# A change to a kernel

A Trainium2 kernel in raw Bass. Each change is traced through the code before it is run; then its result is given, and at the end why.

## The inputs

From the reference program:

~~~python
D_MODEL = 1024
BATCH = 1
SEQ = 256
DEPTH = 2
HEAD_DIM = 64
ROT_DIM = HEAD_DIM // 4
ROPE_THETA = 500000.0
A_HEADS = D_MODEL // HEAD_DIM
A_KV_HEADS = 4
A_GROUP = A_HEADS // A_KV_HEADS
CMP_BLOCK = 32
CMP_STRIDE = 16
CMP_HID = 256
SLC_BLOCK = 64
N_SEL = 16
NSA_WIN = 512
Q_BLOCK = 128
A_Q = A_HEADS * HEAD_DIM
A_KV = A_KV_HEADS * HEAD_DIM
A_SPLITS = tuple(A_Q + i * A_KV for i in range(7))
A_IN = A_Q + 6 * A_KV + 3 * A_HEADS
B_HEADS = D_MODEL // HEAD_DIM
B_KV_HEADS = 2
B_GROUP = B_HEADS // B_KV_HEADS
SWA_WIN = 128
SWA_BLOCK = 128
B_Q = B_HEADS * HEAD_DIM
B_KV = B_KV_HEADS * HEAD_DIM
D_FF = 2816
N_EXPERTS = 8
TOP_K = 2
D_FF_EXPERT = 3584
MOE_BLOCK = 128
N_A_LAYERS = DEPTH // 2
N_B_LAYERS = DEPTH - N_A_LAYERS
N_DENSE = (DEPTH + 1) // 2
N_MOE = DEPTH // 2
ALPHA = (2 * DEPTH) ** 0.25
BETA = (8 * DEPTH) ** -0.25
LN_EPS = 1e-5
NEG = -1e30
FORCE = 1e9
kernel_name = "yoco_nsa_swa_sink_moe_deepnorm"
_drawn_inputs = setup_inputs
def setup_inputs(seed: int = 0) -> dict:
    key = jax.random.key(seed)
    ks = jax.random.split(key, 20)
    f32 = jnp.float32
    nrm = lambda k, shape, s: jax.random.normal(k, shape, f32) * s
    return {
        "x": nrm(ks[0], (BATCH, SEQ, D_MODEL), 1.0),
        "positions": jnp.arange(SEQ, dtype=jnp.int32)[None, :] + jax.random.randint(ks[1], (BATCH, 1), 0, 4096, dtype=jnp.int32),
        "w_in_a": nrm(ks[2], (N_A_LAYERS, D_MODEL, A_IN), D_MODEL ** -0.5),
        "w_out_a": nrm(ks[3], (N_A_LAYERS, A_Q, D_MODEL), BETA * A_Q ** -0.5),
        "cmp_pos": nrm(ks[4], (N_A_LAYERS, 2, CMP_BLOCK, HEAD_DIM), 0.1),
        "cmp_w1": nrm(ks[5], (N_A_LAYERS, 2, CMP_BLOCK * HEAD_DIM, CMP_HID), (CMP_BLOCK * HEAD_DIM) ** -0.5),
        "cmp_w2": nrm(ks[6], (N_A_LAYERS, 2, CMP_HID, HEAD_DIM), CMP_HID ** -0.5),
        "w_kv_shared": nrm(ks[7], (D_MODEL, 2 * B_KV), D_MODEL ** -0.5),
        "w_q_b": nrm(ks[8], (N_B_LAYERS, D_MODEL, B_Q), D_MODEL ** -0.5),
        "w_out_b": nrm(ks[9], (N_B_LAYERS, B_Q, D_MODEL), BETA * B_Q ** -0.5),
        "sinks_b": nrm(ks[10], (N_B_LAYERS, B_HEADS), 0.5),
        "ln_g": 1.0 + nrm(ks[11], (DEPTH, 2, D_MODEL), 0.02),
        "ln_b": nrm(ks[12], (DEPTH, 2, D_MODEL), 0.02),
        "dense_w_in": nrm(ks[13], (N_DENSE, D_MODEL, 2 * D_FF), D_MODEL ** -0.5),
        "dense_w_out": nrm(ks[14], (N_DENSE, D_FF, D_MODEL), BETA * D_FF ** -0.5),
        "moe_router": nrm(ks[15], (N_MOE, D_MODEL, N_EXPERTS), D_MODEL ** -0.5),
        "moe_w_in": nrm(ks[16], (N_MOE, N_EXPERTS, D_MODEL, 2 * D_FF_EXPERT), D_MODEL ** -0.5),
        "moe_w_out": nrm(ks[17], (N_MOE, N_EXPERTS, D_FF_EXPERT, D_MODEL), BETA * D_FF_EXPERT ** -0.5),
    }
def setup_inputs(seed=0):
    import zlib
    import numpy as np
    out = dict(_drawn_inputs(seed))
    spreads = {}
    factors = {'cmp_pos': 3.519, 'sinks_b': 8.0}
    for name, (base, spread) in spreads.items():
        noise = np.random.default_rng([zlib.crc32(name.encode()), seed]).standard_normal(out[name].shape)
        drawn = base * np.exp(spread * noise) if base else spread * noise
        out[name] = __import__('jax').numpy.asarray(drawn.astype(out[name].dtype))
    for name, factor in factors.items():
        out[name] = (out[name] * factor).astype(out[name].dtype)
    return out
~~~

## The kernel

This version passes the check below. Parts that the changes do not touch are left out, as marked.

~~~python
from contextlib import ExitStack
import concourse.bass as bass
from concourse import mybir
from concourse.bass import ds
F32 = mybir.dt.float32
F32R = mybir.dt.float32r
BF16 = mybir.dt.bfloat16
I32 = mybir.dt.int32
ALU = mybir.AluOpType
ACT = mybir.ActivationFunctionType
X = mybir.AxisListType.X
P = 128
SEQ, D, HD = 256, 1024, 64
NT = SEQ // P
DC = D // P
ROT = HD // 4
ROPE_THETA = 500000.0
A_IN, A_KV = 2608, 256
CMP_STRIDE, CMP_HID = 16, 256
# ... lines 20 to 28 left out
UNIT = 2048
RING = 7
SPLITS = 3
# ... lines 32 to 44 left out
AT = {}
# ... lines 46 to 75 left out
def attention_jobs(branches):
    jobs = []
    for pb in range(2):
        for b in range(2):
            for tt in range(NT):
                mine = []
                for br in branches:
                    if br == "cmp" or tt == 0:
                        mine.append((br, pb, b, tt, 0, 4, P))
                    else:
# ... lines 86 to 92 stand in the diff
PROJ_B = [(k, n, tt, w) for n, (k, w) in enumerate([("kv", 256), ("qb0", 512), ("qb1", 512)]) for tt in range(NT)]
# ... lines 94 to 100 stand in the diff
    with ctx:
        def sb(name, shape, dt=F32):
            return ctx.enter_context(nc.sbuf_tensor(name, shape, dt))
# ... lines 104 to 106 left out
        identb = sb("identb", [P, P], BF16)
# ... lines 108 to 125 left out
        w2 = sb("w2", [P, 2, 2, 2, HD])
# ... lines 127 to 149 left out
        base = [-(-nc.sbuf_base // 64) * 64]
# ... lines 151 to 170 left out
        def room(at, *shape, of=None):
            n = 1
            for x_ in shape:
                n *= x_
            v = (arena if of is None else of)[:, at:at + n]
            names = "abcd"[:len(shape)]
            if len(shape) > 1:
                v = v.rearrange(f"p ({' '.join(names)}) -> p {' '.join(names)}", **dict(zip(names[1:], shape[1:])))
            return v
        qT = room(0, 8, SEQ)
        qrT = room(2048, 8, SEQ)
        ksT = room(4096, 2, SEQ)
        kwT = room(4608, 2, SEQ)
        kcT = room(5120, P)
        vs = room(5248, NT, 256)
        vw = room(5760, NT, 256)
        vc = room(6272, P)
        stage = room(6400, 2, 1024)
        kcvT = room(8448, 2, 4, SEQ)
        cmp_in = room(10496, 2, CMP_PAIRS, 64)
        hid = room(8448, 2, CMP_HID)
        hidT = room(8960, 2, 2, P)
        ex = room(8448, 3, 512)
        pT = room(9984, 2, 512)
        actTh = room(0, FF // P, SEQ, of=arena_r)
        actTl = room(5632, FF // P, SEQ, of=arena_r)
        silu = room(11264, 2, 512)
        xgTh = room(0, DC, P, of=arena_r)
# ... lines 199 to 208 left out
        bank = [ctx.enter_context(nc.psum_tensor(f"bank{i}", [P, 512], F32)) for i in range(8)]
# ... lines 210 to 223 left out
        turned = sem("turned")
        moved_a = sem("moved_a")
        moved_v = sem("moved_v")
# ... lines 227 to 230 left out
        staged_v = sem("staged_v")
# ... lines 232 to 234 left out
        cmp_act = sem("cmp_act")
        cmp_kv = sem("cmp_kv")
        kc_ready = sem("kc_ready")
        vc_ready = sem("vc_ready")
        scored = sem("scored")
        shifted = sem("shifted")
# ... lines 241 to 277 left out
        e_added = sem("e_added")
        done = sem("done")
# ... lines 280 to 286 stand in the diff
        out_a = w_out_a[0].rearrange("(a b r d) n -> b d a r n", a=2, b=2, r=4, d=HD)
        out_b = w_out_b[0].rearrange("(b r d) n -> b d r n", b=2, r=8, d=HD)
        def start_item(sp, n):
            kind, c, k = ITEMS[n]
            sig = landed[n % RING]
            slot = ring[:, n % RING, :]
            def rows(count):
                return slot[:, 0:UNIT if count is None else count]
            if kind == "in_a":
                w = min(512, A_IN - 512 * c)
                depth = 4 if w == 512 else DC
                sp.dma_start(slot[:, 0:depth * w].rearrange("p (c n) -> p c n", c=depth),
                             in_a[:, 4 * k:4 * k + depth, 512 * c:512 * c + w]).then_inc(sig, 32)
            elif kind == "cmp":
                sp.dma_start(slot.rearrange("p (j n) -> p j n", j=8),
                             cmp_w1[0, c].rearrange("(j p) n -> p j n", p=P)[:, 8 * k:8 * k + 8, :]).then_inc(sig, 32)
            elif kind in ("out_a", "out_b"):
                for b in range(2):
                    dst = slot[b * HD:(b + 1) * HD, :].rearrange("p (r n) -> p r n", r=4)
                    cols = slice(512 * c, 512 * c + 512)
                    src = out_a[b, :, k, :, cols] if kind == "out_a" else out_b[b, :, 4 * k:4 * k + 4, cols]
                    sp.dma_start(dst, src).then_inc(sig, 16)
            elif kind == "dense_in":
                at = k * FF + 256 * c
                sp.dma_start(slot.rearrange("p (c n) -> p c n", c=DC), d_in[:, :, at:at + 256]).then_inc(sig, 32)
            elif kind == "dense_out":
                sp.dma_start(slot.rearrange("p (c n) -> p c n", c=2), d_out[:, 2 * k:2 * k + 2, :]).then_inc(sig, 32)
# ... lines 314 to 321 stand in the diff
        def slot_of(n):
            return slot_at[n % RING if n < N_FIRST else SLOT[n - N_FIRST]]
# ... lines 324 to 329 left out
        def moved(eng, n):
            if n >= 0:
                mine = [m for m in range(n + 1) if MOVER[m] == MOVER[n]]
                eng.wait_ge(moved_v if MOVER[n] == "v" else moved_a, len(mine))
        T_X = 0
        T_A = T_X + 4
        first_a = [T_A + sum(TURNS[p[0]] for p in PROJ_A[:j]) for j in range(len(PROJ_A) + 1)]
        T_HID = first_a[-1]
        T_JA = T_HID + 1
        T_H1 = T_JA + len(JOBS_A)
        T_H2 = T_H1 + 4
        T_B = T_H2 + 4
        first_b = [T_B + sum(TURNS[p[0]] for p in PROJ_B[:j]) for j in range(len(PROJ_B) + 1)]
        T_JB = first_b[-1]
# ... lines 344 to 350 stand in the diff
        block = ctx.enter_context(nc.Block())
        @block.sync
        def _(sp):
            sp.wait_ge(x_landed, 16)
            for n in range(N_FIRST):
                if n >= RING:
                    sp.wait_ge(split, n - RING + 1)
                start_item(sp, n)
            def expert_item(i, k, expert, first=False):
# ... lines 360 to 362 left out
                if not first or before >= 0:
                    sp.wait_ge(split, N_FIRST + before + 1 + PER_EXPERT * i)
                elif s < RING:
                    sp.wait_ge(split, max(n for n in range(N_FIRST) if n % RING == s) + 1)
# ... lines 367 to 370 left out
                if kind == "o":
                    src = e_out[ds(expert, 1), :, 4 * f + 2 * half:4 * f + 2 * half + 2, :]
# ... lines 373 to 435 left out
        def _(act_e):
# ... lines 437 to 452 left out
            def split_weights(upto):
                for n in range(n_round[0], upto):
                    if n < N_FIRST:
                        act_e.wait_ge(landed[n % RING], 32 * (n // RING + 1))
                    else:
                        expert_landed(act_e, 0, n - N_FIRST)
                    if n >= SPLITS:
                        act_e.wait_ge(used, n - SPLITS + 1)
                    size = size_of(n)
                    act_e.activation(wh[:, n % SPLITS, 0:size], slot_of(n)[:, 0:size], ACT.Copy).then_inc(rounded, 1)
                n_round[0] = max(n_round[0], upto)
            def turn_h(first, tt):
                for q in range(2):
                    n = 2 * tt + q
                    act_e.wait_ge(turned, first + n + 1)
# ... lines 468 to 476 left out
            act_e.wait_ge(small_landed, 16 * 7)
            act_e.activation(routerh[:, :, :], router[:, :, :], ACT.Copy).then_inc(router_high, 1)
            def stage_part(j, proj, base, nturn, last):
                kind, _, tt, w = proj[j]
                act_e.wait_ge(used, last[j // NT] + 1)
                src = bank[j % 4]
                s = stage[:, j % 2, :]
                if j >= 2:
                    act_e.wait_ge(turned, nturn[j - 1])
                if kind == "cmpkv":
                    act_e.activation(s.rearrange("p (g a d) -> p g a d", g=8, a=2)[:, :, 0, :],
                                     src[:, :].rearrange("p (g d) -> p g d", g=8), ACT.Copy).then_inc(staged_a, 1)
                elif kind in ("slckv", "winkv", "kv"):
                    nk = w // 2
                    v = vw if kind == "winkv" else vs
                    act_e.activation(v[:, tt, 0:nk], src[:, nk:w], ACT.Copy)
                    act_e.activation(s[:, 0:nk].rearrange("p (g d) -> p g d", d=HD)[:, :, ROT:],
                                     src[:, 0:nk].rearrange("p (g d) -> p g d", d=HD)[:, :, ROT:], ACT.Copy)\
                         .then_inc(staged_a, 1)
                elif kind == "gate":
                    act_e.activation(gates[:, tt, :], src[:, 0:48], ACT.Sigmoid).then_inc(staged_a, 1)
                elif kind in ("q0", "q1"):
                    act_e.activation(s[:, 0:512].rearrange("p (r b d) -> p b r d", r=4, b=2),
# ... lines 500 to 508 stand in the diff
                    if n % 2 == 0:
                        copy_projection(act_e, n, proj[j], t)
            def copy_projection(eng, n, p, t):
                kind, _, tt, _ = p
                eng.wait_ge(turned, n + 1)
                src = bank[TBANK[n]]
                cols = slice(tt * P, tt * P + P)
                if kind == "cmpkv":
                    act_e.activation(kcvT[0:64, t, :, cols], src[0:64, :].rearrange("p (g n) -> p g n", g=4), ACT.Copy)
                    lo = 1 if tt == 0 else 0
                    act_e.activation(kcvT[64:128, t, :, tt * P + lo - 1:tt * P + P - 1],
                                     src[64:128, :].rearrange("p (g n) -> p g n", g=4)[:, :, lo:], ACT.Copy)\
                         .then_inc(moved_a, 1)
                elif kind in ("slckv", "winkv"):
                    act_e.activation((ksT if kind == "slckv" else kwT)[:, :, cols],
                                     src[:, 0:256].rearrange("p (g n) -> p g n", g=2), ACT.Copy).then_inc(moved_a, 1)
                elif kind in ("q0", "q1"):
                    pb = int(kind[-1])
                    act_e.activation((qrT if t else qT)[:, 4 * pb:4 * pb + 4, cols],
                                     src[:, :].rearrange("p (g n) -> p g n", g=4), ACT.Copy).then_inc(moved_a, 1)
# ... lines 529 to 546 stand in the diff
            projections(PROJ_A, 0, first_a, LAST_A)
# ... lines 548 to 568 stand in the diff
                        if i >= 3:
                            act_e.wait_ge(turned, first + i - 2)
                        for k in range(nh):
                            ins = act_e.activation(ex[:, i % 3, k * w:k * w + w], bank[i % 4][:, k * w:k * w + w],
                                                   ACT.Exp, bias=nb[:, i % 4, k:k + 1], scale=SCALE,
                                                   accum_out=sums[:, i % 4, k:k + 1])
                        if swa:
                            ins = act_e.activation(es[:, i % 4, 0:nh], sn[:, i % 4, 0:nh], ACT.Exp)
                        ins.then_inc(expd, 1)
                    if 2 <= i < len(jobs) + 2 and (first + i - 2) % 2 == 0:
                        n = first + i - 2
                        act_e.wait_ge(turned, n + 1)
                        if i >= 4:
                            act_e.wait_ge(summed, base + i - 3)
                        act_e.activation(pT[:, n % 2, :], bank[4 + n % 2][:, :], ACT.Copy).then_inc(moved_a, 1)
                    if i >= 4:
                        _, pb, b, tt, _, _, _, _, closes = jobs[i - 4]
                        if closes:
                            act_e.wait_ge(summed, base + i - 3)
                            act_e.activation(hTh[b * 64:b * 64 + 64, 4 * pb:4 * pb + 4, tt * P:tt * P + P],
                                             bank[6 + accs % 2][b * 64:b * 64 + 64, :].rearrange("p (r n) -> p r n", r=4),
                                             ACT.Copy).then_inc(heads_high, 1)
                            accs += 1
            def norm_part(k, first):
                for tt in range(NT):
                    act_e.wait_ge(var_ready, NT * k + tt + 1)
                    act_e.activation(std[:, tt, 0:1], std[:, tt, 1:2], ACT.Sqrt).then_inc(std_ready, 1)
                    if k < 3:
# ... lines 597 to 603 stand in the diff
                if c < N_DENSE:
                    n = AT["dense_in"] + 2 * c
                    split_weights(n + 1 + SPLITS)
# ... lines 607 to 610 left out
                if c >= 1:
                    act_e.wait_ge(act_ready, c)
                    act_e.activation(actTh[:, 2 * c - 2:2 * c, :],
                                     silu[:, (c - 1) % 2, :].rearrange("p (a n) -> p a n", a=2), ACT.Copy)\
                         .then_inc(act_high, 1)
            split_weights(AT["dense_out"] + N_DENSE + 1)
# ... lines 617 to 623 stand in the diff
                expert_used(act_e, i, k - SPLITS)
                n = N_FIRST + k
                act_e.activation(wh[:, n % SPLITS, :], slot_at[SLOT[k % PER_EXPERT]], ACT.Copy).then_inc(rounded, 1)
# ... lines 627 to 662 left out
        def _(pe):
# ... lines 664 to 667 left out
            def product(out_, lhs, rhs, start, stop):
                (lh, ll), (rh, rl) = lhs, rhs
                pe.matmul(out_, lh, rh, start=start, stop=False, skip_group_check=True)
                pe.matmul(out_, ll, rh, start=False, stop=False, skip_group_check=True)
                return pe.matmul(out_, lh, rl, start=False, stop=stop, skip_group_check=True)
            def both(n, depth, size=UNIT):
                return [part(n, tile, size).rearrange("p (c n) -> p c n", c=depth) for tile in (wh, wl)]
            def turn(n, sources):
                before = [m for m in range(n) if TBANK[m] == TBANK[n]]
                if before:
                    moved(pe, before[-1])
                b = bank[TBANK[n]]
                at = 0
                for src in sources:
                    rows, cols = src.shape[0], 1
                    ins = pe.transpose(b[:, at:at + rows], src, ident[0:rows, 0:rows])
                    at += rows
                ins.then_inc(turned, 1)
# ... lines 686 to 697 left out
            def project(m, proj, base, last):
                _, _, _, w = proj[NT * m]
                first_item = (last[m - 1] if m else last[0] - (1 if w == 512 else 0) - 1) + 1
                depth = 4 if w == 512 else DC
                if base + NT * m == NT:
                    pe.wait_ge(post_moved, 1)
                if base + NT * m >= 4:
                    pe.wait_ge(staged_v, base + NT * m - 2)
                for n in range(first_item, last[m] + 1):
                    ready(n)
                    wts = both(n, depth, DC * w if w < 256 else UNIT)
                    for tt in range(NT):
                        for c in range(depth):
                            cc_ = (n - first_item) * depth + c
                            lhs = [t[:, cc_, tt * P:tt * P + P] for t in (hTh, hTl)]
                            ins = product(bank[(NT * m + tt) % 4][:, 0:w], lhs, [t[:, c, :] for t in wts],
                                          cc_ == 0, cc_ == DC - 1)
                    ins.then_inc(used, 1)
            def turn_projection(j, proj, base, first):
                kind, _, tt, w = proj[j]
                pe.wait_ge(staged_a, base + j + 1)
                pe.wait_ge(staged_v, base + j + 1)
                s = stage[:, j % 2, :]
                if kind == "cmpkv":
                    for kv in range(2):
                        turn(first[j] + kv, [s[:, (4 * kv + g) * P:(4 * kv + g + 1) * P] for g in range(4)])
                elif kind in ("slckv", "winkv"):
                    turn(first[j], [s[:, g * P:(g + 1) * P] for g in range(2)])
                elif kind in ("q0", "q1"):
                    for t in range(2):
# ... lines 728 to 768 stand in the diff
                        pe.wait_ge(expd, base + i - 3)
                        mix_part(n_out, 0, 0, i - len(jobs))
                    if i < len(jobs):
                        br, pb, b, tt, h0, nh, w, _, _ = jobs[i]
                        if base + i >= 4:
                            pe.wait_ge(expd, base + i - 3)
                        sc = bank[i % 4]
                        if br == "cmp":
# ... lines 777 to 785 stand in the diff
                                "swa": ksT[half, 0, 0:w]}[br]
                        for k in range(nh):
                            ins = pe.matmul(sc[:, k * w:k * w + w], q[half, 4 * pb + h0 + k, tt * P:tt * P + P], keys,
# ... lines 789 to 793 left out
                    if i >= 3:
                        br, pb, b, tt, h0, nh, w, opens, closes = jobs[i - 3]
# ... lines 796 to 801 left out
                        cols = slice(0, P) if br in ("cmp", "swa") else slice(P * pb, P * pb + P)
                        if w == P:
                            lhs = v if br == "cmp" else v[:, 0, cols]
                            ins = pe.matmul(acc[:, :], lhs, pT[:, n % 2, :], start=opens, stop=closes,
                                            skip_group_check=True)
# ... lines 807 to 817 left out
            def mix_part(n0, k, half, tt):
# ... lines 819 to 821 left out
                wts = both(n, 4)
                for r in range(4):
                    lhs = [t[:, 4 * k + r, tt * P:tt * P + P] for t in (hTh, hTl)]
# ... lines 825 to 830 left out
            def mix_out(n0, heads):
                pe.wait_ge(heads_out, heads)
# ... lines 833 to 835 left out
            def next_h(k, first):
                for n in range(4):
                    pe.wait_ge(h_ready, 4 * k + n + 1)
# ... lines 839 to 847 stand in the diff
                if c >= 2:
                    pe.wait_ge(act_ready, c - 1)
                for gu in range(2):
                    n = AT["dense_in"] + 2 * c + gu
                    ready(n)
                    wts = both(n, DC)
# ... lines 854 to 860 left out
            for c, tt in [(c, tt) for c in range(N_DENSE - 2) for tt in range(NT)] +\
# ... lines 862 to 866 left out
                wts = both(n, 2)
                for half in range(2):
# ... lines 869 to 874 left out
                        ins.then_inc(used, 1)
                    elif c == N_DENSE - 1:
# ... lines 877 to 885 stand in the diff
            for c in range(DC):
                ins = product(bank[6][0:NE, 0:SEQ], [t[:, c, :] for t in (routerh, routerl)],
# ... lines 888 to 971 left out
        def _(dve):
# ... lines 973 to 978 left out
            def split_weights(upto):
                for n in range(n_split[0], upto):
                    dve.wait_ge(rounded, n + 1)
                    size = size_of(n)
                    dve.tensor_tensor(wl[:, n % SPLITS, 0:size], slot_of(n)[:, 0:size],
                                      wh[:, n % SPLITS, 0:size].bitcast(F32), ALU.subtract).then_inc(split, 1)
                n_split[0] = max(n_split[0], upto)
# ... lines 986 to 1031 left out
            def rot2_of(dst, heads, at):
                v = rot2[:, 0:heads, at:at + 8]
                return v.rearrange("p (b r) d -> p b r d", b=2) if len(dst.shape) == 4 else v
            def stage_part(j, proj, base, nturn):
                kind, _, tt, w = proj[j]
                if j >= 1:
                    dve.wait_ge(staged_v, base + j)
                dve.wait_ge(staged_a, base + j + 1)
                src = bank[j % 4]
                s = stage[:, j % 2, :]
                if j >= 2:
                    dve.wait_ge(turned, nturn[j - 1])
                if kind == "cmpkv":
                    dve.tensor_copy(s.rearrange("p (g a d) -> p g a d", g=8, a=2)[:, :, 1, :],
                                    src[:, :].rearrange("p (g d) -> p g d", g=8)).then_inc(staged_v, 1)
                elif kind in ("slckv", "winkv", "kv"):
                    nk = w // 2
                    rotate(src[:, 0:nk].rearrange("p (g d) -> p g d", d=HD)[:, :, 0:ROT],
                           s[:, 0:nk].rearrange("p (g d) -> p g d", d=HD)[:, :, 0:ROT], tt, nk // HD)\
                        .then_inc(staged_v, 1)
                elif kind == "gate":
                    dve.tensor_scalar(gates[:, tt, 0:16], gates[:, tt, 0:16], seen[:, tt:tt + 1], None, ALU.mult)\
                       .then_inc(staged_v, 1)
                elif kind in ("q0", "q1"):
                    dst = s[:, 512:1024].rearrange("p (r b d) -> p b r d", r=4, b=2)
                    dve.tensor_copy(dst[:, :, :, ROT:],
                                    src[:, :].rearrange("p (b r d) -> p b r d", b=2, r=4)[:, :, :, ROT:])
# ... lines 1059 to 1067 stand in the diff
                for t, n in enumerate(range(first[j], first[j + 1])):
                    if n % 2 == 0:
                        continue
                    dve.wait_ge(turned, n + 1)
                    src = bank[TBANK[n]]
                    four = src[:, :].rearrange("p (g n) -> p g n", g=4)
                    if kind == "cmpkv":
                        lo = 1 if tt == 0 else 0
                        dve.tensor_copy(kcvT[0:64, t, :, cols], four[0:64])
                        ins = dve.tensor_copy(kcvT[64:128, t, :, tt * P + lo - 1:tt * P + P - 1], four[64:128, :, lo:])
                    elif kind in ("slckv", "winkv"):
                        ins = dve.tensor_copy((ksT if kind == "slckv" else kwT)[:, :, cols],
                                              src[:, 0:256].rearrange("p (g n) -> p g n", g=2))
                    elif kind in ("q0", "q1"):
                        pb = int(kind[-1])
                        ins = dve.tensor_copy((qrT if t else qT)[:, 4 * pb:4 * pb + 4, cols], four)
# ... lines 1084 to 1090 stand in the diff
                moved(dve, first_a[2] - 2)
                for kv in range(2):
                    for g in range(4):
                        by_row = kcvT[:, kv, g, :].rearrange("p (n s two) -> p s n two", s=8, two=2)[:, :, :, 0]
                        for upper in range(2):
                            pos = posT[:, kv, 8 * upper:8 * upper + 8].rearrange("p (j n) -> p j n", n=1)\
                                .to_broadcast([P, 8, N_CMP])
                            ins = dve.tensor_tensor(cmp_in[:, kv, 8 * upper:8 * upper + 8, 16 * g:16 * g + N_CMP],
# ... lines 1099 to 1113 stand in the diff
                        if m == 2:
                            dve.wait_ge(cmp_high, 1)
                            dve.tensor_tensor(cmp_l[:, :, :, :], cmp_in, cmp_h[:, :, :, :].bitcast(F32), ALU.subtract)\
# ... lines 1117 to 1132 stand in the diff
                        step(dve.tensor_reduce(mx[:, i % 4, 0:nh], bank[i % 4][:, :].rearrange("p (k n) -> p k n", k=nh),
                                               X, ALU.max))
                        if swa:
# ... lines 1136 to 1143 left out
                    if 1 <= i <= len(jobs):
                        br, pb, b, tt, h0, nh, w, _, _ = jobs[i - 1]
# ... lines 1146 to 1184 left out
            def scale(k, tt):
                dve.wait_ge(std_ready, NT * k + tt + 1)
                step(dve.reciprocal(std[:, tt, 1:2], std[:, tt, 0:1]))
                for q in range(2):
                    cols = slice(512 * q, 512 * q + 512)
                    dve.scalar_tensor_tensor(out=h[:, tt, cols], in0=pre[:, tt, cols], scalar=std[:, tt, 1:2],
                                             in1=lnp[:, 1, cols], op0=ALU.mult, op1=ALU.add).then_inc(h_ready, 1)
            def norm(k, banks, mixes, after, first):
# ... lines 1193 to 1203 left out
                add_mix(banks[0][1], 1, 0)
                dve.wait_ge(used, after + 1)
                add_mix(banks[1][1], 1, 1)
# ... lines 1207 to 1213 stand in the diff
                if c < N_DENSE:
                    n = AT["dense_in"] + 2 * c + 1
                    split_weights(n + SPLITS)
# ... lines 1217 to 1223 left out
                    dve.tensor_tensor(actTl[there], silu[:, (c - 1) % 2, :].rearrange("p (a n) -> p a n", a=2),
                                      actTh[there].bitcast(F32), ALU.subtract).then_inc(act_low, 1)
# ... lines 1226 to 1232 stand in the diff
            def build_pick(at, value):
                if value is not None:
# ... lines 1235 to 1357 left out
~~~

## The check

Each version is built for the chip and then run in the instruction-level simulator with its race detector on. The run must end, and the outputs must be finite and agree with the reference within bounds. A version can fail by a data race, a semaphore race, a deadlock, NaN or inf, wrong values, a read of memory that it has not written, or a refusal by the build. The simulator fills memory that was never written with NaN and refuses most reads of bytes that still belong to an earlier tile.

## Change 1, to the kernel above

~~~diff
--- before.py
+++ after.py
@@ -86,7 +86,7 @@
                         mine += [(br, pb, b, tt, 0, 2, SEQ), (br, pb, b, tt, 2, 2, SEQ)]
                 jobs += [(*j, n == 0, n == len(mine) - 1) for n, j in enumerate(mine)]
     return jobs
-JOBS_A = attention_jobs(("cmp", "slc", "win"))
+JOBS_A = attention_jobs(("slc", "win", "cmp"))
 JOBS_B = attention_jobs(("swa",))
 PROJ_A = [(k, n, tt, w) for n, (k, w) in enumerate(
     [("cmpkv", 512), ("slckv", 512), ("winkv", 512), ("gate", 48), ("q0", 512), ("q1", 512)]) for tt in range(NT)]
@@ -94,7 +94,7 @@
 LAST_A = [AT["in_a"] + n for n in (1, 3, 5, 6, 8, 10)]
 LAST_B = [AT["kv"] + n for n in (0, 2, 4)]
 N_DENSE = FF // 256
-TURNS = {"cmpkv": 2, "slckv": 1, "winkv": 1, "gate": 0, "q0": 2, "q1": 2, "kv": 1, "qb0": 0, "qb1": 2}
+TURNS = {"cmpkv": 2, "slckv": 1, "winkv": 1, "gate": 0, "q0": 2, "q1": 2, "kv": 1, "qb0": 1, "qb1": 1}
 def decoder_kernel(nc, x, positions, w_in_a, w_out_a, cmp_pos, cmp_w1, cmp_w2, w_kv_shared, w_q_b, w_out_b,
                    sinks_b, ln_g, ln_b, dense_w_in, dense_w_out, moe_router, moe_w_in, moe_w_out, out):
     ctx = ExitStack()
@@ -280,7 +280,7 @@
         in_a = w_in_a[0].rearrange("(c p) n -> p c n", p=P)
         d_in = dense_w_in[0].rearrange("(c p) n -> p c n", p=P)
         d_out = dense_w_out[0].rearrange("(c p) n -> p c n", p=P)
-        q_b = w_q_b[0].rearrange("(c p) n -> p c n", p=P)
+        q_b = w_q_b[0].rearrange("(c p) (b a n) -> p c b a n", p=P, b=2, a=2)
         kv_w = w_kv_shared.rearrange("(c p) n -> p c n", p=P)
         e_in = moe_w_in[0].rearrange("e (c p) n -> e p c n", p=P)
         e_out = moe_w_out[0].rearrange("e (c p) n -> e p c n", p=P)
@@ -314,8 +314,9 @@
             elif kind == "kv":
                 sp.dma_start(slot.rearrange("p (c n) -> p c n", c=DC), kv_w).then_inc(sig, 32)
             else:
-                sp.dma_start(slot.rearrange("p (c n) -> p c n", c=4),
-                             q_b[:, 4 * k:4 * k + 4, 512 * c:512 * c + 512]).then_inc(sig, 32)
+                for b in range(2):
+                    sp.dma_start(slot.rearrange("p (c b n) -> p c b n", c=4, b=2)[:, :, b, :],
+                                 q_b[:, 4 * k:4 * k + 4, b, c, :]).then_inc(sig, 16)
         def size_of(n):
             return DC * 48 if n < N_FIRST and ITEMS[n][:2] == ("in_a", 5) else UNIT
         BEFORE = [32 * sum(1 for n in range(N_FIRST) if n % RING == s) for s in range(RING)] + [0] * 4
@@ -344,7 +345,7 @@
         T_H3 = T_JB + len(JOBS_B)
         T_END = T_H3 + 4
         MOVER = ["v" if n % 2 else "a" for n in range(T_END)]
-        TBANK = [4 + n % 4 if n < T_HID or T_B <= n < T_JB else 4 + n % 2 for n in range(T_END)]
+        TBANK = [4 + n % 4 if n < first_a[-3] or T_B <= n < T_JB else 4 + n % 2 for n in range(T_END)]
         for first, b in ((T_X, 4), (T_H1, 4), (T_H2, 0), (T_H3, 4)):
             MOVER[first:first + 4] = "vvvv"
             TBANK[first:first + 4] = range(b, b + 4)
@@ -500,9 +501,8 @@
                                      src[:, :].rearrange("p (b r d) -> p b r d", b=2, r=4), ACT.Copy)\
                          .then_inc(staged_a, 1)
                 else:
-                    b = int(kind[-1])
-                    act_e.activation(s.rearrange("p (r b d) -> p b r d", r=8, b=2)[:, b, :, ROT:],
-                                     src[:, :].rearrange("p (r d) -> p r d", r=8)[:, :, ROT:], ACT.Copy)\
+                    act_e.activation(s[:, 0:512].rearrange("p (r b d) -> p b r d", r=4, b=2)[:, :, :, ROT:],
+                                     src[:, :].rearrange("p (b r d) -> p b r d", b=2, r=4)[:, :, :, ROT:], ACT.Copy)\
                          .then_inc(staged_a, 1)
             def take_turned(j, proj, first):
                 for t, n in enumerate(range(first[j], first[j + 1])):
@@ -529,18 +529,17 @@
                 elif kind == "kv":
                     act_e.activation(ksT[:, 0, cols], src[:, 0:P], ACT.Copy).then_inc(moved_a, 1)
                 else:
-                    act_e.activation(qrT[:, 4 * t:4 * t + 4, cols],
+                    pb = int(kind[-1])
+                    act_e.activation(qrT[:, 4 * pb:4 * pb + 4, cols],
                                      src[:, :].rearrange("p (g n) -> p g n", g=4), ACT.Copy).then_inc(moved_a, 1)
             def projections(proj, base, first, last):
-                for m in range(len(last) + 1):
-                    if m < len(last):
-                        split_weights(last[m] + SPLITS)
+                for m in range(len(last)):
+                    split_weights(last[m] + SPLITS)
                     if m >= 1:
                         for tt in range(NT):
                             take_turned(NT * (m - 1) + tt, proj, first)
-                    if m < len(last):
-                        for tt in range(NT):
-                            stage_part(NT * m + tt, proj, base, first, last)
+                    for tt in range(NT):
+                        stage_part(NT * m + tt, proj, base, first, last)
                     if m == 1 and proj is PROJ_A:
                         act_e.wait_ge(cmp_sum, 1)
                         act_e.activation(cmp_h[:, :, :, :], cmp_in, ACT.Copy).then_inc(cmp_high, 1)
@@ -548,21 +547,29 @@
             n_cmp = AT["cmp"] + 3
             split_weights(n_cmp + SPLITS)
             act_e.wait_ge(used, n_cmp + 1)
-            act_e.activation(hid[0:64, :, :].rearrange("p a b -> p (a b)"), bank[0][0:64, :], ACT.Gelu_apprx_tanh)\
+            act_e.activation(hid[0:64, :, :].rearrange("p a b -> p (a b)"), bank[6][0:64, :], ACT.Gelu_apprx_tanh)\
                  .then_inc(cmp_act, 1)
             load_norm(0)
             split_weights(n_cmp + SPLITS + 1)
-            if T_HID % 2 == 0:
-                act_e.wait_ge(turned, T_HID + 1)
-                for twice in range(2):
-                    ins = act_e.activation(hidT.rearrange("p a c n -> p (a c) n")[:, :, 64 * twice:64 * twice + 64],
-                                           bank[TBANK[T_HID]][:, 0:256].rearrange("p (g n) -> p g n", g=4), ACT.Copy)
-                ins.then_inc(moved_a, 1)
-            act_e.wait_ge(cmp_kv, 1)
-            act_e.activation(kcT, bank[1][:, 0:P], ACT.Copy).then_inc(kc_ready, 1)
-            def attention(jobs, base, first, acc_base, swa):
+            for tt in range(NT):
+                take_turned(len(PROJ_A) - NT + tt, PROJ_A, first_a)
+            def compress():
+                if T_HID % 2 == 0:
+                    act_e.wait_ge(turned, T_HID + 1)
+                    for twice in range(2):
+                        ins = act_e.activation(hidT.rearrange("p a c n -> p (a c) n")[:, :, 64 * twice:64 * twice + 64],
+                                               bank[TBANK[T_HID]][:, 0:256].rearrange("p (g n) -> p g n", g=4), ACT.Copy)
+                    ins.then_inc(moved_a, 1)
+                act_e.wait_ge(cmp_kv, 1)
+                act_e.activation(kcT, bank[7][:, 0:P], ACT.Copy).then_inc(kc_ready, 1)
+            def take_last_b():
+                for tt in range(NT):
+                    take_turned(len(PROJ_B) - NT + tt, PROJ_B, first_b)
+            def attention(jobs, base, first, acc_base, swa, prepare):
                 accs = acc_base
                 for i in range(len(jobs) + 4):
+                    if i == 1:
+                        prepare()
                     if i < len(jobs):
                         _, pb, b, tt, h0, nh, w, _, _ = jobs[i]
                         act_e.wait_ge(shifted, base + i + 1)
@@ -597,7 +604,7 @@
                         turn_h(first, tt)
                 if k < 3:
                     load_norm(k + 1)
-            attention(JOBS_A, 0, T_JA, 0, False)
+            attention(JOBS_A, 0, T_JA, 0, False, compress)
             split_weights(AT["out_a"] + 5)
             norm_part(0, T_H1)
             for c in range(N_DENSE + 1):
@@ -617,7 +624,7 @@
             norm_part(1, T_H2)
             projections(PROJ_B, len(PROJ_A), first_b, LAST_B)
             split_weights(AT["out_b"] + SPLITS)
-            attention(JOBS_B, len(JOBS_A), T_JB, 8, True)
+            attention(JOBS_B, len(JOBS_A), T_JB, 8, True, take_last_b)
             split_weights(N_FIRST + 1)
             def split_expert(i, k):
                 expert_landed(act_e, i, k)
@@ -728,41 +735,53 @@
                         turn(first[j] + t, [s[:, 512 * t + r * P:512 * t + (r + 1) * P] for r in range(4)])
                 elif kind == "kv":
                     turn(first[j], [s[:, 0:P]])
-                elif kind == "qb1":
-                    for t in range(2):
-                        turn(first[j] + t, [s[:, (4 * t + r) * P:(4 * t + r + 1) * P] for r in range(4)])
+                elif kind in ("qb0", "qb1"):
+                    turn(first[j], [s[:, r * P:(r + 1) * P] for r in range(4)])
             def projections(proj, base, first, last):
-                for m in range(len(last) + 1):
-                    if m < len(last):
-                        project(m, proj, base, last)
+                for m in range(len(last)):
+                    project(m, proj, base, last)
                     if m >= 1:
                         for tt in range(NT):
                             turn_projection(NT * (m - 1) + tt, proj, base, first)
             projections(PROJ_A, 0, first_a, LAST_A)
             pe.wait_ge(cmp_low, 1)
+            for n in range(first_a[-3] - 4, first_a[-3]):
+                moved(pe, n)
             for kv in range(2):
                 for k in range(2):
                     n = AT["cmp"] + 2 * kv + k
                     ready(n)
                     wts = both(n, 8)
                     for j in range(8):
-                        ins = product(bank[0][0:64, 256 * kv:256 * kv + 256],
+                        ins = product(bank[6][0:64, 256 * kv:256 * kv + 256],
                                       [t[:, kv, 8 * k + j, :] for t in (cmp_h, cmp_l)], [t[:, j, :] for t in wts],
                                       (k == 0 and j == 0), (k == 1 and j == 7))
                     ins.then_inc(used, 1)
-            pe.wait_ge(cmp_act, 1)
-            turn(T_HID, [hid[0:64, kv, c * P:c * P + P] for kv in range(2) for c in range(2)])
-            moved(pe, T_HID)
-            for c in range(2):
-                pe.matmul(bank[1][:, 0:P], w2[:, 0, c, :, :].rearrange("p a d -> p (a d)"), hidT[:, 0, c, :],
-                          start=(c == 0), stop=(c == 1))
-            for c in range(2):
-                ins = pe.matmul(bank[1][:, P:2 * P], hidT[:, 1, c, :], w2[:, 1, c, :, :].rearrange("p a d -> p (a d)"),
-                                start=(c == 0), stop=(c == 1))
-            ins.then_inc(cmp_kv, 1)
-            def attention(jobs, base, first, acc_base, n_out):
+            for tt in range(NT):
+                turn_projection(len(PROJ_A) - NT + tt, PROJ_A, 0, first_a)
+            def compress():
+                pe.wait_ge(cmp_act, 1)
+                turn(T_HID, [hid[0:64, kv, c * P:c * P + P] for kv in range(2) for c in range(2)])
+                moved(pe, T_HID)
+                for c in range(2):
+                    pe.matmul(bank[7][:, 0:P], w2[:, 0, c, :, :].rearrange("p a d -> p (a d)"), hidT[:, 0, c, :],
+                              start=(c == 0), stop=(c == 1))
+                for c in range(2):
+                    ins = pe.matmul(bank[7][:, P:2 * P], hidT[:, 1, c, :], w2[:, 1, c, :, :].rearrange("p a d -> p (a d)"),
+                                    start=(c == 0), stop=(c == 1))
+                ins.then_inc(cmp_kv, 1)
+                pe.wait_ge(kc_ready, 1)
+                pe.wait_ge(vc_ready, 1)
+            def turn_last_b():
+                for tt in range(NT):
+                    turn_projection(len(PROJ_B) - NT + tt, PROJ_B, len(PROJ_A), first_b)
+                moved(pe, T_JB - 1)
+                moved(pe, T_JB - 2)
+            def attention(jobs, base, first, acc_base, n_out, prepare):
                 accs = acc_base
                 for i in range(len(jobs) + 3):
+                    if i == 2:
+                        prepare()
                     if i == len(jobs):
                         pe.wait_ge(heads_out, acc_base + 4)
                     if len(jobs) <= i < len(jobs) + 2:
@@ -777,9 +796,11 @@
                             mask = cmpmask[:, tt, 2 * pb + b, :]
                         else:
                             m = window if br == "swa" else causal
-                            mask = m[:, 1, :] if tt == 0 else m[:, :, :].rearrange("p a n -> p (a n)")
-                        mask = mask.rearrange("p (a n) -> p a n", a=1).to_broadcast([P, nh, w])
-                        pe.matmul(sc[:, :], identb[:, :], mask, start=True, stop=False, skip_group_check=True)
+                            mask = m[:, :, :].rearrange("p a n -> p (a n)") if br == "swa" and tt else m[:, 1, :]
+                        wm = mask.shape[1]
+                        mask = mask.rearrange("p (a n) -> p a n", a=1).to_broadcast([P, nh, wm])
+                        pe.matmul(sc[:, :].rearrange("p (k n) -> p k n", k=nh)[:, :, w - wm:], identb[:, :], mask,
+                                  start=True, stop=False, skip_group_check=True)
                         q = qT if br == "cmp" else qrT
                         half = slice(64 * b, 64 * b + 64)
                         keys = {"cmp": kcT[half, :], "slc": ksT[half, pb, 0:w], "win": kwT[half, pb, 0:w],
@@ -839,9 +860,9 @@
                     tt, q = n // 2, n % 2
                     turn(first + n, [h[:, tt, (4 * q + c) * P:(4 * q + c + 1) * P] for c in range(4)])
                 moved(pe, first + 3)
-            pe.wait_ge(kc_ready, 1)
-            pe.wait_ge(vc_ready, 1)
-            attention(JOBS_A, 0, T_JA, 0, AT["out_a"])
+            moved(pe, T_HID - 1)
+            moved(pe, T_HID - 2)
+            attention(JOBS_A, 0, T_JA, 0, AT["out_a"], compress)
             mix_out(AT["out_a"], 8)
             next_h(0, T_H1)
             for c in range(N_DENSE):
@@ -877,9 +898,9 @@
                         ins.then_inc(mixed, 1)
             next_h(1, T_H2)
             projections(PROJ_B, len(PROJ_A), first_b, LAST_B)
-            moved(pe, T_JB - 1)
-            moved(pe, T_JB - 2)
-            attention(JOBS_B, len(JOBS_A), T_JB, 8, AT["out_b"])
+            moved(pe, first_b[-3] - 1)
+            moved(pe, first_b[-3] - 2)
+            attention(JOBS_B, len(JOBS_A), T_JB, 8, AT["out_b"], turn_last_b)
             mix_out(AT["out_b"], 16)
             next_h(2, T_H3)
             pe.wait_ge(router_low, 1)
@@ -1059,9 +1080,9 @@
                     rotate(src[:, :].rearrange("p (r d) -> p r d", r=8)[:, :, 0:ROT], dst[:, :, :, 0:ROT], tt, 8)\
                         .then_inc(staged_v, 1)
                 else:
-                    b = int(kind[-1])
                     rotate(src[:, :].rearrange("p (r d) -> p r d", r=8)[:, :, 0:ROT],
-                           s.rearrange("p (r b d) -> p b r d", r=8, b=2)[:, b, :, 0:ROT], tt, 8).then_inc(staged_v, 1)
+                           s[:, 0:512].rearrange("p (r b d) -> p b r d", r=4, b=2)[:, :, :, 0:ROT], tt, 8)\
+                        .then_inc(staged_v, 1)
             def take_turned(j, proj, first):
                 kind, _, tt, _ = proj[j]
                 cols = slice(tt * P, tt * P + P)
@@ -1084,7 +1105,8 @@
                     elif kind == "kv":
                         ins = dve.tensor_copy(ksT[:, 0, cols], src[:, 0:P])
                     else:
-                        ins = dve.tensor_copy(qrT[:, 4 * t:4 * t + 4, cols], four)
+                        pb = int(kind[-1])
+                        ins = dve.tensor_copy(qrT[:, 4 * pb:4 * pb + 4, cols], four)
                     ins.then_inc(moved_v, 1)
             def build_cmp_in():
                 moved(dve, first_a[2] - 1)
@@ -1099,15 +1121,13 @@
                                                     by_row[:, :, upper:upper + N_CMP], pos, ALU.add)
                 ins.then_inc(cmp_sum, 1)
             def projections(proj, base, first, last):
-                for m in range(len(last) + 1):
-                    if m < len(last):
-                        split_weights(last[m] + SPLITS)
+                for m in range(len(last)):
+                    split_weights(last[m] + SPLITS)
                     if m >= 1:
                         for tt in range(NT):
                             take_turned(NT * (m - 1) + tt, proj, first)
-                    if m < len(last):
-                        for tt in range(NT):
-                            stage_part(NT * m + tt, proj, base, first)
+                    for tt in range(NT):
+                        stage_part(NT * m + tt, proj, base, first)
                     if proj is PROJ_A:
                         if m == 1:
                             build_cmp_in()
@@ -1117,16 +1137,24 @@
                                .then_inc(cmp_low, 1)
             projections(PROJ_A, 0, first_a, LAST_A)
             split_weights(AT["cmp"] + 3 + SPLITS + 1)
-            if T_HID % 2:
-                dve.wait_ge(turned, T_HID + 1)
-                for twice in range(2):
-                    ins = dve.tensor_copy(hidT.rearrange("p a c n -> p (a c) n")[:, :, 64 * twice:64 * twice + 64],
-                                          bank[TBANK[T_HID]][:, 0:256].rearrange("p (g n) -> p g n", g=4))
-                ins.then_inc(moved_v, 1)
-            dve.wait_ge(kc_ready, 1)
-            dve.tensor_copy(vc, bank[1][:, P:2 * P]).then_inc(vc_ready, 1)
-            def attention(jobs, base, first, swa, heads):
+            for tt in range(NT):
+                take_turned(len(PROJ_A) - NT + tt, PROJ_A, first_a)
+            def compress():
+                if T_HID % 2:
+                    dve.wait_ge(turned, T_HID + 1)
+                    for twice in range(2):
+                        ins = dve.tensor_copy(hidT.rearrange("p a c n -> p (a c) n")[:, :, 64 * twice:64 * twice + 64],
+                                              bank[TBANK[T_HID]][:, 0:256].rearrange("p (g n) -> p g n", g=4))
+                    ins.then_inc(moved_v, 1)
+                dve.wait_ge(kc_ready, 1)
+                dve.tensor_copy(vc, bank[7][:, P:2 * P]).then_inc(vc_ready, 1)
+            def take_last_b():
+                for tt in range(NT):
+                    take_turned(len(PROJ_B) - NT + tt, PROJ_B, first_b)
+            def attention(jobs, base, first, swa, heads, prepare):
                 for i in range(len(jobs) + 4):
+                    if i == 1:
+                        prepare()
                     if i < len(jobs):
                         br, pb, b, tt, h0, nh, w, _, _ = jobs[i]
                         dve.wait_ge(scored, base + i + 1)
@@ -1207,7 +1235,7 @@
                 center(1)
                 scale(k, 1)
                 turn_h(first)
-            attention(JOBS_A, 0, T_JA, False, 0)
+            attention(JOBS_A, 0, T_JA, False, 0, compress)
             split_weights(AT["out_a"] + 4)
             norm(0, ((0, 1), (2, 3)), 0, AT["out_a"] + 3, T_H1)
             for c in range(N_DENSE + 1):
@@ -1226,7 +1254,7 @@
             norm(1, ((4, 5), (6, 7)), 2, AT["dense_out"] + N_DENSE - 1, T_H2)
             projections(PROJ_B, len(PROJ_A), first_b, LAST_B)
             split_weights(AT["out_b"] + SPLITS)
-            attention(JOBS_B, len(JOBS_A), T_JB, True, 8)
+            attention(JOBS_B, len(JOBS_A), T_JB, True, 8, take_last_b)
             split_weights(N_FIRST)
             norm(2, ((0, 1), (2, 3)), 5, AT["out_b"] + 3, T_H3)
             split_weights(N_FIRST + SPLITS)
~~~

### Trace

**Step 1. The hunks, in order.**
- `JOBS_A`: branch order becomes slc, win, cmp.
- `TURNS`: qb0 and qb1 turn once each; `q_b` is viewed as (b a n).
- q_b DMA: two DMAs of +16 on `landed`, in place of one of +32.
- `TBANK`: the four-bank rotation ends at `first_a[-3]` instead of `T_HID`.
- ACT qb staging and copying: `stage[:, j%2, 0:512]`, `qrT[:, 4*pb:...]`.
- ACT, PE and DVE `projections`: the trailing trip is removed, and the last pair's turns move out of it.
- Compression: bank 0 becomes 6 and bank 1 becomes 7. Its second half becomes `compress()`, called inside `attention` at i==1 (ACT, DVE) and at i==2 (PE).
- PE masks: they cover only the last `wm` columns of each head.
- B: the last turns move into `turn_last_b`/`take_last_b`, called inside attention B. The waits before both attentions now name earlier turns.

**Step 2. Turn numbers.** T_A=4. PROJ_A has 4+2+2+0+4+4=16 turns, so T_HID=20 and T_JA=21. `first_a[-3]`=first_a[10]=16. Turns 16 to 19 are q1's and use banks 4,5,4,5; T_HID uses bank 4. JOBS_A has 4×(3+5)=32 jobs, so T_H1=53, T_H2=57, T_B=61. PROJ_B has 6 turns, 61 to 66, in banks 5,6,7,4,5,6. T_JB=67 and `first_b[-3]`=65. `moved` derives its counts from `MOVER`, so these numbers stay consistent.

**Step 3. q_b layout.** Item c, half b reads columns b·512 + c·256 onward: four heads of group b. Each row block is c=4, b=2, n=256, which is 2048 elements and fills `UNIT`. The bank then holds (b r d), and ACT reads it with `"p (b r d) -> p b r d", b=2, r=4`. DVE writes the rotary part into the same (r b d) stage. `rot2_of` handles the four-dimensional destination. Two increments of 16 reach the 32 awaited, and only 32 is awaited. This place is consistent.

**Step 4. Partial mask.** For slc and win with tt=1, w=256 and wm=128, so the mask lands at columns 128..255 of each of 2 heads, with start=True. Are the unmasked columns stale? The Trainium skill's PSUM page says a first matmul clears the written-bits of the whole 2 KiB bank over the quadrants it writes, and a later matmul without that flag overwrites where the bit is clear. The key matmul therefore overwrites 0..127 and adds at 128..255. Earlier positions are all visible under causal masking, and NSA_WIN=512 exceeds 256. Sound, assuming the unseen tail of the key matmul call has start=False.

**Step 5. Can compress deadlock?** ACT at i=0 awaits `shifted` 1, which needs `scored` 1 from PE's i=0. PE issues i=0 and i=1 without awaiting exp (`if base + i >= 4`). At i=2 PE awaits `cmp_act`, which was incremented earlier, turns hid, then awaits move 20, which ACT makes in its i==1 call. ACT awaits `cmp_kv`, DVE awaits `kc_ready`, and PE awaits `kc_ready` and `vc_ready`. No cycle appears.

**Step 6. Banks 6 and 7 in A.** PE awaits moves 12 to 15 before writing bank 6, and those are the last four rotation turns. Gelu reads bank 6, and `cmp_act` is awaited before the i=3 accumulator. Bank 7 is read for kcT and vc, and both ready semaphores are awaited at i=2. Ordered.

**Step 7. Arena bytes around compress.** The printed rooms are `hid = room(8448, 2, CMP_HID)`, elements 8448..8959; `hidT = room(8960, 2, 2, P)`, 8960..9471; and `ex = room(8448, 3, 512)`, where slot 0 is 8448..8959 and slot 1 is 8960..9471. All lie in `arena`. So hid is exactly ex slot 0 on partitions 0..63, and hidT is ex slot 1.

Previously every read of hid preceded attention. Does anything now keep job 0's exp away from hid?
- ACT order: gelu into hid, `take_turned`, then attention i=0. Job 0 is (slc, pb 0, b 0, tt 0, nh 4, w 128), and `ex[:, i % 3, k * w:k * w + w]` with i=0 writes 8448..8959 in four activations. Only at i==1 does `prepare()` run.
- PE order: scores 0, scores 1, then at i==2 `turn(T_HID, [hid[0:64, kv, ...]])` reads 8448..8959.

ACT's waits before that write are `shifted` 1 (from DVE, from `scored` 1, which PE raises before the turn) and any `turned` wait. The printed one is `if i >= 3`, which is absent at i=0. No printed wait makes exp 0 follow turn 20.

In the other direction, PE awaits `cmp_act`, raised at gelu, and `moved` of turn 18, made before attention. Its `expd` wait starts at i=4. So nothing orders the write against the read. The race is open, and where exp wins, PE transposes probabilities instead of the hidden layer, which would spoil kcT and vc.

**Step 8. Does hidT suffer the same?** ACT writes hidT in `prepare()` at i==1 and then awaits `cmp_kv`, which follows PE's matmuls on hidT. Exp 1 comes afterwards in the same iteration. That alias is closed by `act_e.wait_ge(cmp_kv, 1)`. Slot 0 alone is exposed.

**Step 9. Score banks against the last staged projection.** In A, q1 is j=10,11 in banks 2,3, while scores 0,1 use banks 0,1. Those last held q0 (j=8,9), whose staging `turn_projection` awaited. Scores 2 follows the q1 turns, which awaited staging. Clean.

In B, qb1 is j=4,5 in banks `(NT * m + tt) % 4` = 0,1. Scores for jobs 0 and 1 also use `bank[i % 4]` = 0,1. Before them PE awaits moves 64 and 63 only. ACT and DVE make those moves in `take_turned`, ahead of `stage_part(4)`. The `staged_a`/`staged_v` waits for j=4,5 sit in `turn_last_b`, at i==2, after scores 0 and 1. The `expd` wait at i=0 is for 32-3=29, already met from attention A.

So PE's mask matmul may write bank 0 while ACT and DVE still read qb1 from it. This is a second unordered pair, and by the PSUM page a TensorE write beside a ScalarE or VectorE access of one bank and quadrant is also a collision.

**Step 10. Remaining places.** `take_last_b` copies turns 65 and 66 (banks 5 and 6). PE's `moved(T_JB - 1)` and `moved(T_JB - 2)` come before mixing at i=3, so accumulator bank 6 is safe. Jobs with pb=0 need only the qb0 half of qrT, which moves 63 and 64 cover. Stage slots for q1 are turned before PROJ_B. No build refusal is visible: the new operands are views of the same buffers, within one bank each.

**Step 11. Weighing.** The first fault met is in attention A: ACT's exp of job 0 writes ex slot 0 over hid while PE's T_HID transpose of hid is unordered with it. The bank 0/1 pair in attention B comes later and is of the same kind. Wrong values would follow from either, but a race detector should report the unordered access first. The left-out lines could overturn this only by holding an `expd` wait on PE before i=2, and even then hid would already be overwritten. The forecast is a data race.

Verdict before the run: it fails with a data race (chance of passing: 3 in 100).

### Result

The version failed with a data race.

~~~text
RaceCondition: Single-core race (core 0)
WRITE(arena_61) without proper synchronization with prior op READ(arena_61) which is PE instruction #469, but this WRITE is only synchronized with PE instructions through #463.
Prior Instruction I-2352 :  PE Matmult wait:S[moved_a]>=8 out=[dt.float32@bank4_set:[[512, 128], [1, 64]]] in=[dt.float32@ident_set:[[128, 64], [1, 64]], dt.float32@arena_61_set+8448:[[12544, 64], [1, 128]]] start_tensor_calc=True stop_tensor_calc=True is_transpose=True tile_size=(64, 128) tile_position=(0, 0) 
Current Instruction I-903 : ACT Activation wait:S[shifted]>=1 out=[dt.float32@arena_61_set+8448:[[12544, 128], [1, 128]], dt.float32@sums_set:[[16, 128], [1, 1]]] in=[dt.float32@bank0_set:[[512, 128], [1, 128]], dt.float32@nb_set:[[16, 128], [1, 1]], 0.125, 0] func=ActivationFunctionType.Exp 
~~~

## Trying a fix

Step 7 found it: PE #469, bank4, `moved_a` 8, is turn 20's first read of hid at +8448; I-903 is exp 0, ordered only through #463. ACT must await turn 20 before exp 0, keeping the overlap. Step 9's pair needs PE to await the last `staged_v`.

~~~diff
--- before.py
+++ after.py
@@ -574,4 +574,6 @@
                         _, pb, b, tt, h0, nh, w, _, _ = jobs[i]
                         act_e.wait_ge(shifted, base + i + 1)
+                        if i == 0 and not swa:
+                            act_e.wait_ge(turned, T_HID + 1)
                         if i >= 3:
                             act_e.wait_ge(turned, first + i - 2)
@@ -901,4 +903,5 @@
             moved(pe, first_b[-3] - 1)
             moved(pe, first_b[-3] - 2)
+            pe.wait_ge(staged_v, len(PROJ_A) + len(PROJ_B))
             attention(JOBS_B, len(JOBS_A), T_JB, 8, AT["out_b"], turn_last_b)
             mix_out(AT["out_b"], 16)
~~~

`turned` reaches 21 only after all hid transposes. PE gets there after scores 0 and 1 without needing an exp, so no cycle forms. In B, `staged_v` 18 follows both engines' reads of banks 0 and 1, and its stagings need only turns through 64, already issued. Later increments are ordered. The remaining risk is a fault that the first race hid, perhaps in left-out softmax lines or the reordered branches, so passing is likely but not certain. Chance of passing: 85 in 100.

The patched version passed the check.

The pass confirms that job 0's exp can wait for turn 20 without a deadlock, and the wait cures that race. Exp 0 now also follows score 1, which PE issues ahead of turn 20. The `staged_v` wait was never tested alone, so step 9's race rests on the printed code. That wait is slightly wide: score 0 writes bank 0, yet also waits for bank 1's staging. The patched version was not run on a chip.

## Why change 1 failed

The rule comes from the code and the message: a write that reuses a buffer's bytes must be ordered after the last read of what they held. Before the change, PE ran the T_HID transpose and awaited `kc_ready` ahead of any score, so `shifted` implied it. A chip could be harmed too: the Trainium skill's architecture page says engines run in parallel, ordered only by semaphores, so the transpose can take probabilities (not run).

The trace in hindsight. The forecast was right, by the real cause, and step 7 decided it. False: step 11, "could overturn this only by holding an `expd` wait on PE"; that would not protect hid, whereas a DVE wait on the transpose before `shifted` would have. The message settles that no such wait ordered it. The same step overstates "Wrong values would follow from either": for hid, as step 7 has it, they follow only where exp 0's write comes before the read, and for banks 0 and 1 they depend on timing too.

Step 9's second race, qb1 staging against scores in banks 0 and 1, was never reported, because the run stopped at the first. The code supports it: turns 63 and 64 precede that staging. Before the change, the last trip of PE's `projections` ran qb1's `turn_projection`, with its `staged_a` and `staged_v` waits, ahead of any score. The patched version puts the staging, though not the turns, ahead of the scores again with one `staged_v` wait at 18, since DVE awaits `staged_a` before each of its own stagings.

Step 4 leaned on an unseen start flag.

To carry over. When a block is moved later, into a loop already running, list every buffer and bank that it reads or writes, and every wait that moves with it. Check which accesses now issued ahead of it share those bytes, or relied on those waits, and were ordered only because the block used to come first.
